# A change to a kernel

A Trainium2 kernel in raw Bass for eight cores. Each change is traced through the code before it is run; then its result is given, and at the end why.

## The reference

~~~python
import math
import jax, jax.numpy as jnp
from jax import lax
D_MODEL = 1024
BATCH = 8
SEQ = 2048
DEPTH = 2
N_A = max(1, DEPTH // 2)
N_B = DEPTH - N_A
D_CONV = D_MODEL
CONV_K = 3
N_HEADS = 16
HEAD_DIM = D_MODEL // N_HEADS
D_ATTN = N_HEADS * HEAD_DIM
Q_BLOCK = 128
EPS = 1e-6
def rmsnorm(x, g):
    xf = x.astype(jnp.float32)
    y = xf * lax.rsqrt(jnp.mean(xf * xf, axis=-1, keepdims=True) + EPS)
    return (y * g.astype(jnp.float32)).astype(x.dtype)
def modulation(c, w, b, n):
    m = jax.nn.silu(c) @ w + b
    return jnp.split(m, n, axis=-1)
def modulated_norm(x, g, shift, scale):
    return rmsnorm(x, g) * (1.0 + scale[:, None, :]) + shift[:, None, :]
def causal_dwconv(u, w):
    return lax.conv_general_dilated(
        u, w[:, None, :].astype(u.dtype), window_strides=(1,),
        padding=[(CONV_K - 1, 0)], dimension_numbers=("NWC", "WIO", "NWC"),
        feature_group_count=u.shape[-1])
def short_conv_layer(x, c, mod_w, mod_b, norm_g, w_in, conv_w, w_out):
    shift, scale, gate = modulation(c, mod_w, mod_b, 3)
    h = modulated_norm(x, norm_g, shift, scale)
    proj = h @ w_in
    b_gate, c_gate, u, z = jnp.split(proj, 4, axis=-1)
    y = b_gate * causal_dwconv(c_gate * u, conv_w)
    y = y * jax.nn.silu(z)
    return x + gate[:, None, :] * (y @ w_out)
def stick_breaking_attention(q, k, v):
    seq = q.shape[2]
    inv_sqrt_d = 1.0 / math.sqrt(q.shape[-1])
    outs = []
    for i in range(seq // Q_BLOCK):
        q0 = i * Q_BLOCK
        kend = q0 + Q_BLOCK
        qb = q[:, :, q0:kend].astype(jnp.float32)
        kb = k[:, :, :kend].astype(jnp.float32)
        vb = v[:, :, :kend]
        z = jnp.einsum('bhqd,bhkd->bhqk', qb, kb) * inv_sqrt_d
        qpos = q0 + jnp.arange(Q_BLOCK)[:, None]
        kpos = jnp.arange(kend)[None, :]
        mask = kpos < qpos
        log_beta = jax.nn.log_sigmoid(z)
        log_1m_beta = jnp.where(mask, log_beta - z, 0.0)
        suffix = lax.cumsum(log_1m_beta, axis=3, reverse=True) - log_1m_beta
        a = jnp.where(mask, jnp.exp(log_beta + suffix), 0.0)
        outs.append(jnp.einsum('bhqk,bhkd->bhqd', a.astype(vb.dtype), vb))
    return jnp.concatenate(outs, axis=2)
def split_heads(t):
    b, s, _ = t.shape
    return t.reshape(b, s, N_HEADS, HEAD_DIM).transpose(0, 2, 1, 3)
def stick_breaking_layer(x, c, k, v, mod_w, mod_b, norm_g, w_qz, w_out):
    shift, scale, gate = modulation(c, mod_w, mod_b, 3)
    h = modulated_norm(x, norm_g, shift, scale)
    proj = h @ w_qz
    q, z = jnp.split(proj, 2, axis=-1)
    o = stick_breaking_attention(split_heads(q), k, v)
    b, _, s, _ = o.shape
    o = o.transpose(0, 2, 1, 3).reshape(b, s, D_ATTN)
    o = o * jax.nn.silu(z)
    return x + gate[:, None, :] * (o @ w_out)
def setup_inputs(seed: int = 0) -> dict:
    key = jax.random.key(seed)
    ks = jax.random.split(key, 20)
    D = D_MODEL
    nrm = lambda k, shape, s: jax.random.normal(k, shape, jnp.float32) * s
    return {
        "x": nrm(ks[0], (BATCH, SEQ, D), 1.0),
        "c": nrm(ks[1], (BATCH, D), 1.0),
        "a_mod_w": nrm(ks[2], (N_A, D, 3 * D), 0.02),
        "a_mod_b": nrm(ks[3], (N_A, 3 * D), 0.01),
        "a_norm_g": 1.0 + nrm(ks[4], (N_A, D), 0.02),
        "a_w_in": nrm(ks[5], (N_A, D, 4 * D_CONV), D ** -0.5),
        "a_conv_w": nrm(ks[6], (N_A, CONV_K, D_CONV), CONV_K ** -0.5),
        "a_w_out": nrm(ks[7], (N_A, D_CONV, D), D_CONV ** -0.5),
        "kv_mod_w": nrm(ks[8], (D, 2 * D), 0.02),
        "kv_mod_b": nrm(ks[9], (2 * D,), 0.01),
        "kv_norm_g": 1.0 + nrm(ks[10], (D,), 0.02),
        "w_kv": nrm(ks[11], (D, 2 * D_ATTN), D ** -0.5),
        "b_mod_w": nrm(ks[12], (N_B, D, 3 * D), 0.02),
        "b_mod_b": nrm(ks[13], (N_B, 3 * D), 0.01),
        "b_norm_g": 1.0 + nrm(ks[14], (N_B, D), 0.02),
        "b_w_qz": nrm(ks[15], (N_B, D, 2 * D_ATTN), D ** -0.5),
        "b_w_out": nrm(ks[16], (N_B, D_ATTN, D), D_ATTN ** -0.5),
        "final_norm_g": 1.0 + nrm(ks[17], (D,), 0.02),
    }
def reference(x, c, a_mod_w, a_mod_b, a_norm_g, a_w_in, a_conv_w, a_w_out,
              kv_mod_w, kv_mod_b, kv_norm_g, w_kv,
              b_mod_w, b_mod_b, b_norm_g, b_w_qz, b_w_out, final_norm_g):
    k = v = None
    for layer in range(DEPTH):
        if layer < N_A:
            x = short_conv_layer(x, c, a_mod_w[layer], a_mod_b[layer], a_norm_g[layer],
                                 a_w_in[layer], a_conv_w[layer], a_w_out[layer])
        else:
            if layer == N_A:
                kv_shift, kv_scale = modulation(c, kv_mod_w, kv_mod_b, 2)
                hkv = modulated_norm(x, kv_norm_g, kv_shift, kv_scale)
                k_flat, v_flat = jnp.split(hkv @ w_kv, 2, axis=-1)
                k, v = split_heads(k_flat), split_heads(v_flat)
            j = layer - N_A
            x = stick_breaking_layer(x, c, k, v, b_mod_w[j], b_mod_b[j], b_norm_g[j],
                                     b_w_qz[j], b_w_out[j])
    return rmsnorm(x, final_norm_g)
~~~

## The kernel

This version passes the check below. Parts that the changes do not touch are left out, as marked.

~~~python
import contextlib
import numpy as np
import concourse.bass as bass
import concourse.mybir as mybir
from concourse.bass_utils import run_bass_kernel_spmd
F32 = mybir.dt.float32
BF16 = mybir.dt.bfloat16
AF = mybir.ActivationFunctionType
ALU = mybir.AluOpType
D = 1024
S = 2048
NB = 8
TT = 512
NTT = S // TT
EPS = 1e-6
NSTG = 6
RING = 4096
ARENA = 52336
NX, NL, NZG = 5, 3, 6
NY, NSQ = 14, 4
GMA, GMKV, GMB = 0, 8, 16
GORDER = [1, 2, 3, 0]
CHUNKS = list(range(8, 16)) + list(range(0, 8)) + list(range(16, 64))
REDUCES = {8: 4, 9: 4, 10: 4, 11: 4, 12: 3, 13: 3, 14: 3, 15: 2, 16: 4, 17: 3, 18: 3, 19: 3, 20: 4, 21: 4}
OUTS = {11: (0, 0, 3), 12: (0, 3, 6), 13: (0, 6, 8), 17: (1, 0, 3), 18: (1, 3, 6), 19: (1, 6, 8), 25: (2, 0, 3), 26: (2, 3, 6), 27: (2, 6, 8)}
NORMS = [(0, 0), (1, 0), (2, 0), (3, 0), (0, 1), (1, 1), (2, 1), (3, 1)]
SQUARES = {1: 3, 2: 11, 3: 15, 4: 18, 5: 21, 6: 28}
NORMALIZE = {7: 1, 15: 2, 22: 3}
POOL_NORMALIZE = {22: (4, 0, 3), 23: (4, 3, 6), 24: (4, 6, 8), 25: (5, 0, 3), 26: (5, 3, 6), 27: (5, 6, 8)}
def squares_in(k):
    return [(no, c) for no, k0 in SQUARES.items() for c in {0: (0, 1), 1: (2, 3, 4), 2: (5, 6, 7)}.get(k - k0, ())]
EMAX = 2.0 ** 31
ZMAX = 2.0 ** 60
class Task:
    def __init__(self, kind, jh, tt=0, jo=0, nsteps=1, bank=True, free_at=1, after=()):
        self.kind, self.jh, self.tt, self.jo = kind, jh, tt, jo
        self.nsteps, self.bank, self.free_at = nsteps, bank, free_at
        self.after, self.bankno = list(after), 7
        self.bank_free, self.at, self.done = None, {}, False
COUNTS = {
    ("prep", 0): ["prep", "prep"], ("prep", 1): ["b3", "b3", "b3"],
# ... lines 42 to 49 left out
FREED_BY = {"prep": "b3", "k": "kq", "q": "kq", "v": "vev", "z": "zb", "out": "xb", "fin": "ln"}
class Waits:
    def __init__(self, e):
        self.e, self.passed = e, {}
    def wait_ge(self, sem, value):
        if value > self.passed.get(sem.name, 0):
            self.passed[sem.name] = value
            self.e.wait_ge(sem, value)
def make_units():
    return [(jh, qt, b) for jh in range(8) for qt in range(4) for b in range(2 * qt + 1, -1, -1)]
class Plan:
    def __init__(self, units, counts):
# ... lines 62 to 66 left out
        self.queue, self.outs, self.inflight = [], [], []
# ... lines 68 to 73 left out
        for s in range(-4, n + 2):
# ... lines 75 to 89 left out
            if self.outs and self.outs[0][0] <= s:
                self.start(self.outs, s, self.early[s])
            self.advance(self.second[s])
            if self.queue and self.queue[0][0] <= s:
                self.start(self.queue, s, self.main[s])
            else:
                self.start(self.outs, s, self.main[s])
        where = self.main[n + 1]
        while self.queue or self.outs or self.inflight:
            self.start(self.outs, 10 ** 6, where)
            self.start(self.queue, 10 ** 6, where)
            self.advance(where)
    def add(self, ready, task):
        self.queue.append([ready, task])
        self.task[(task.kind, task.jh, task.tt)] = task
    def queue_pair(self, jh, ready):
        if jh == 0:
            self.add(ready, Task("prep", 0, nsteps=6))
        for tt in range(NTT):
            self.add(ready, Task("k", jh, tt, nsteps=2, after=[self.task[("prep", jh, 0)]] if tt == 0 else ()))
            self.add(ready, Task("q", jh, tt, nsteps=2))
            self.add(ready, Task("v", jh, tt, nsteps=2))
            self.add(ready, Task("z", jh, tt, nsteps=6))
        if jh + 2 < 8:
            self.add(ready, Task("load", jh + 2, bank=False))
        if jh + 1 < 8:
            self.add(ready, Task("prep", jh + 1, nsteps=6))
    def front_part(self):
        prep = self.queue.pop(0)[1]
        prep.bankno = 6
        for i in range(prep.nsteps):
            self.step(prep, i, self.front_prep)
        tasks = [t for _, t in self.queue if t.kind in "kqvz"]
        self.queue = [e for e in self.queue if e[1] not in tasks]
        sums = [Task("sum", 0, 3, jo, nsteps=4, bank=False) for jo in range(8)]
        norm = Task("norm", 0, 3, nsteps=3, bank=False)
        freed = {}
        begin = {i: [t] for i, t in enumerate(tasks[:12])}
        begin.update({14 + i: [t] for i, t in enumerate(tasks[12:])})
        for i in range(8):
            begin[i].append(sums[i])
        begin[11].append(norm)
        for i in range(24):
            self.advance(self.front)
            for t in begin.get(i, ()):
                if t.bank:
                    p = tasks.index(t)
                    t.bankno = (128 + p) % 6
                    t.bank_free = ("gemm", 128 + p - 6) if p < 6 else (FREED_BY[tasks[p - 6].kind], tasks[p - 6].at[FREED_BY[tasks[p - 6].kind]])
                self.step(t, 0, self.front)
                self.inflight.append([t, 1])
        assert not self.inflight
        self.bank_busy, self.freed = False, None
    def end_chain(self, s, jh, qt):
        if jh % 4 == 3:
            outs = [Task("out", jh // 4, qt, jo, nsteps=2) for jo in range(8)]
            self.outs += [[s + 1, t] for t in outs]
            if jh == 3 and qt == 3:
                self.outs.append([s + 1, Task("wo", 1, bank=False, after=outs)])
            if jh == 7:
                self.outs.append([s + 1, Task("fin", jh, qt, nsteps=8, free_at=4, after=outs)])
        if qt == 3 and jh + 2 < 8:
            self.queue_pair(jh + 2, s)
    def step(self, task, i, where):
        where.append((task, i))
        for name in COUNTS.get((task.kind, i), ()):
            self.cnt[name] = self.cnt.get(name, 0) + 1
            task.at[name] = self.cnt[name]
        if task.bank and i == task.free_at:
            self.freed = (FREED_BY[task.kind], task.at[FREED_BY[task.kind]])
            self.bank_busy = False
        if i == task.nsteps - 1:
            task.done = True
    def advance(self, where):
        for ent in list(self.inflight):
            self.step(ent[0], ent[1], where)
            ent[1] += 1
            if ent[0].done:
                self.inflight.remove(ent)
    def start(self, queue, s, where):
        while queue and queue[0][0] <= s:
            t = queue[0][1]
            if (t.bank and self.bank_busy) or any(not a.done for a in t.after):
                return
            queue.pop(0)
# ... lines 175 to 181 left out
    def ensure(self, keys, where):
        while not all(k in self.task and self.task[k].done for k in keys):
            self.advance(where)
            self.start(self.queue, 10 ** 6, where)
def b_is_last(unit):
    return unit[2] == 0
def build_nc():
    nc = bass.Bass("TRN2", target_bir_lowering=False, dynamic_dma_scratch_size=RING)
    dram = lambda name, shape, kind: nc.dram_tensor(name, shape, F32, kind=kind).ap()
# ... lines 191 to 197 left out
    wBo_d = dram("wBo", [8, 128, D], "ExternalInput")
    out_d = dram("outT", [128, 8, S], "ExternalOutput")
    st = contextlib.ExitStack()
    with st:
        sb = lambda name, shape, dt: st.enter_context(nc.sbuf_tensor(name, shape, dt))
# ... lines 203 to 208 left out
        wch = sb("wch_sb", [128, 2, 8, 512], BF16)
        wo = sb("wo_sb", [128, 2, D], BF16)
        cst = sb("cst_sb", [128, 3, 128], BF16)
        scratch = sb("scratch_sb", [128, ARENA], BF16)
        ps = st.enter_context(nc.psum_tensor("ps", [128, 8, 512], F32))
        def carver(at0=0):
            at = [at0]
            def carve(shape, dt):
                n = int(np.prod(shape))
                n16 = (n * (2 if dt == F32 else 1) + 15) // 16 * 16
                assert at[0] + n16 <= ARENA
                ap = scratch[:, at[0]:at[0] + n16]
                at[0] += n16
                if dt == F32:
                    ap = ap.bitcast(F32)
                ap = ap[:, 0:n]
                if len(shape) == 2:
                    ap = ap.rearrange("p (a b) -> p a b", a=shape[0])
                elif len(shape) == 3:
                    ap = ap.rearrange("p (a b c) -> p a b c", a=shape[0], b=shape[1])
                elif len(shape) == 4:
                    ap = ap.rearrange("p (a b c d) -> p a b c d", a=shape[0], b=shape[1], c=shape[2])
                return ap
            return carve
        cb_ = carver()
        zg = cb_([NZG, S], BF16)
        kT = cb_([2, S], BF16)
        qT = cb_([2, S], BF16)
        Vt = cb_([2, 16, 128], BF16)
        cb_ = carver(6 * S * 2)
        woB = cb_([2, D], BF16)
        mask = cb_([2, 256], BF16)
        Pb = cb_([2, 2, TT], BF16)
        cb_ = carver(6 * S * 2 + 6 * D)
        vbias = cb_([2, 128], F32)
        bias3 = cb_([2, 4], F32)
        nbz = cb_([2, 1], F32)
        ez = cb_([1, TT], F32)[:, 0, :]
        zb = cb_([1, TT], F32)[:, 0, :]
        Xb = cb_([NX, 2, 2, TT], BF16)
        DLb = cb_([NL, 2, TT], BF16)
        ca = carver()
        wchX = ca([6, 8, 512], BF16)
        woX = ca([6, D], BF16)
        crep = ca([1, D], F32)[:, 0, :]
        csb = ca([2, TT], F32)
        acc = csb
        szb = ca([2, TT], F32)
        bsb = ca([1, TT], F32)[:, 0, :]
        cu = ca([2, TT + 2], F32)
        carry = ca([8, 2], F32)
        bias4 = ca([8, 4], F32)
        yj = ca([NY, TT], BF16)
        sq = ca([NSQ, TT], BF16)
        rstd = ca([2, TT], F32)
        shbc = ca([8, 128], BF16)
        sqF = wch[:, 0, 0:3, :]
        rstdF = wch[:, 0, 4:8, :].rearrange("p a b -> p (a b)").bitcast(F32).rearrange("p (a b) -> p a b", a=2)
        WCH = lambda k: wch[:, k] if k < 2 else wchX[:, k - 2]
        WO = lambda k: wo[:, k] if k < 2 else woX[:, k - 2]
        buf_of = lambda i: i % NSTG if i < 36 else 4 + i % 2
        nth_of = [sum(buf_of(i2) == buf_of(i) for i2 in range(i + 1)) for i in range(64)]
        def stage(i):
            b = buf_of(i)
            if b < 4:
                return xT[:, 2 * b:2 * b + 2, 3 * TT:]
            return xn[:, 3, 4 * (b - 4):4 * (b - 3), :].rearrange("p a b -> p (a b)").bitcast(F32).rearrange("p (a b) -> p a b", a=2)
        WOB = lambda k: wo[:, k] if k < 2 else woB[:, k - 2]
        U, SL, ONES = cst[:, 0, :], cst[:, 1, :], cst[:, 2, :]
        tl = lambda t: slice(t * TT, (t + 1) * TT)
        sem = lambda name: st.enter_context(nc.semaphore(name))
        s_c, s_v = sem("s_c"), sem("s_v")
        s_x = [sem("s_x%d" % t) for t in range(NTT)]
        s_m = [sem("s_modin%d" % k) for k in range(NSTG)]
        s_w = [sem("s_w%d" % k) for k in range(8)]
        s_wo = [sem("s_wo%d" % k) for k in range(8)]
        s_wob = sem("s_wob")
        s_res = sem("s_res")
        s_cst, s_gate, s_nP, s_zc, s_zg = sem("s_cst"), sem("s_gate"), sem("s_nP"), sem("s_zc"), sem("s_zg")
        s_silc, s_sq, s_ln, s_rst = sem("s_silc"), sem("s_sq"), sem("s_ln"), sem("s_rst")
        s_csb, s_sz, s_bs, s_acc, s_halo, s_carry = (sem("s_" + k) for k in ("csb", "sz", "bs", "acc", "halo", "carry"))
        s_E, s_L, s_P = sem("s_E"), sem("s_L"), sem("s_P")
        s_kq, s_ez, s_zb, s_zl, s_zs = sem("s_kq"), sem("s_ez"), sem("s_zb"), sem("s_zl"), sem("s_zs")
        s_red, s_mod, s_der, s_nA, s_nB = sem("s_red"), sem("s_mod"), sem("s_der"), sem("s_nA"), sem("s_nB")
        s_zero, s_b4 = sem("s_zero"), sem("s_b4")
        s_cu, s_t1, s_t2, s_y, s_xa = sem("s_cu"), sem("s_t1"), sem("s_t2"), sem("s_y"), sem("s_xa")
        s_b3, s_fold, s_vev, s_xb, s_fx = sem("s_b3"), sem("s_fold"), sem("s_vev"), sem("s_xb"), sem("s_fx")
        s_min, s_M, s_F, s_T, s_D, s_A, s_oz = (sem("s_" + k) for k in ("min", "M", "F", "T", "D", "A", "oz"))
        s_st, s_prepA, s_g, s_oA = sem("s_st"), sem("s_prepA"), [sem("s_g%d" % g) for g in range(4)], sem("s_oA")
        s_prep, s_pj, s_out = sem("s_prep"), sem("s_pj"), sem("s_out")
        s_qk, s_m1, s_av = sem("s_qk"), sem("s_m1"), sem("s_av")
        freed_sem = {"b3": s_b3, "kq": s_kq, "vev": s_vev, "zb": s_zb, "xb": s_xb, "ln": s_ln}
        units = make_units()
        n = len(units)
        plan = Plan(units, {"sq": 64, "st": 64, "ln": 8, "rst": 8})
        c0_of = lambda u: max(0, 256 * (units[u][2] - 2 * units[u][1]))
        first = lambda u: units[u][2] == 2 * units[u][1] + 1
        last = lambda u: units[u][2] == 0
        masked = lambda u: units[u][2] >= 2 * units[u][1]
        m_upto = [0]
        for u in range(n):
            m_upto.append(m_upto[-1] + masked(u))
        gate = lambda jh, qt: zg[:, jh % NZG, tl(qt)]
        BG = ps[:, 7, :]
        bank = lambda t: ps[:, t.bankno, :]
        emptied = [s_csb, s_cu, s_sz, s_bs]
        def bank_emptied(w, no):
            if no >= 0:
                w.wait_ge(emptied[no % 4], no // 4 + 1)
        def normalized(w, tt):
            if tt < 2:
                w.wait_ge(s_nP, 8 * (tt + 1))
            else:
                w.wait_ge(s_nB, 8 * (tt - 1))
        def pool(e):
            w = Waits(e)
            e.memset(cst[:], 1.0).then_inc(s_cst, 1)
            w.wait_ge(s_cst, 1)
# ... lines 327 to 330 left out
            def load(src, j, dst, sem_w):
                for h in range(2):
                    e.dma_start(out=dst[:, 4 * h:4 * h + 4, :], in_=src[j, :, 4 * h:4 * h + 4, :]).then_inc(sem_w, 16)
# ... lines 334 to 341 left out
            for k in range(32):
# ... lines 343 to 345 left out
                if k in POOL_NORMALIZE:
                    no, c0, c1 = POOL_NORMALIZE[k]
                    tt = NORMS[no][0]
                    w.wait_ge(s_rst, no + 1)
                    w.wait_ge(s_g[3], 8 * (tt + 1))
                    w.wait_ge(s_xa, 8 * (tt + 1))
                    for c in range(c0, c1):
                        e.tensor_tensor(out=xn[:, tt, c, :], in0=xT[:, c, tl(tt)], in1=rstd[:, no % 2, :], op=ALU.mult).then_inc(s_nP, 1)
                if k in (25, 26):
                    w.wait_ge(s_g[3], k)
                    load(wB_d, k - 25, wch[:, k - 25], s_w[k - 25])
            def part(items):
                for t, i in items:
                    if t.kind == "load":
                        buf = t.jh % 2
                        w.wait_ge(s_pj, 16 * (t.jh - 1))
                        load(wB_d, t.jh, wch[:, buf], s_w[buf])
                    elif t.kind == "wo":
                        w.wait_ge(s_out, 32)
                        for j in range(4):
                            e.dma_start(out=WOB(j), in_=wBo_d[4 + j]).then_inc(s_wob, 16)
                    elif t.kind == "z" and i == 2:
                        w.wait_ge(s_ez, t.at["ez"])
                        e.tensor_scalar(out=ez, in0=ez, scalar1=ZMAX, scalar2=None, op0=ALU.min).then_inc(s_zc, 1)
                    elif t.kind == "z" and i == 5:
                        w.wait_ge(s_zb, t.at["zb"])
                        w.wait_ge(s_zs, t.at["zs"])
                        if t.jh >= NZG:
                            w.wait_ge(s_out, 8 * (t.tt + 1))
                        e.tensor_tensor(out=gate(t.jh, t.tt), in0=zb, in1=ez, op=ALU.mult).then_inc(s_zg, 1)
            part(plan.front)
            w.wait_ge(s_oA, 32)
            e.memset(mask, 1.0).then_inc(s_cst, 1)
            w.wait_ge(s_cst, 4)
            e.affine_select(out=mask, in_=mask, pattern=[[-1, 2], [1, 256]], compare_op=ALU.is_gt, fill=0.0, base=0,
                            channel_multiplier=-2).then_inc(s_cst, 1)
            for j in range(4):
                e.dma_start(out=WOB(j), in_=wBo_d[j]).then_inc(s_wob, 16)
            for s in range(-4, n + 2):
                part(plan.first[s])
                part(plan.early[s])
                part(plan.second[s])
                part(plan.main[s])
        def sync(e):
            w = Waits(e)
            def x_in(t):
                e.dma_start(out=xT[:, :, tl(t)], in_=xT_d[:, :, tl(t)]).then_inc(s_x[t], 16)
            e.dma_start(out=crep[:], in_=crep_d).then_inc(s_c, 16)
            e.dma_start(out=vecs[:], in_=vecs_d).then_inc(s_v, 16)
# ... lines 395 to 412 left out
            for s in range(-4, n + 2):
                for t, i in plan.first[s] + plan.second[s] + plan.main[s]:
                    if t.kind == "fin" and i == 7:
                        w.wait_ge(s_fx, t.at["fx"])
                        e.dma_start(out=out_d[:, :, tl(t.tt)], in_=xT[:, :, tl(t.tt)]).then_inc(s_res, 16)
            w.wait_ge(s_res, 16 * NTT)
        def tensor(e):
            w = Waits(e)
            def stats(no, cs, src):
                for c in cs:
                    w.wait_ge(s_sq, 8 * no + c + 1)
                    if c == 0 and no > 0:
                        w.wait_ge(s_ln, no)
                    e.matmul(ps[:, 7, :], lhsT=ONES, rhs=src[:, c % src.shape[1], :], start=(c == 0), stop=(c == 7)).then_inc(s_st, 1)
            def out_a(tt, jo):
                w.wait_ge(s_y, 8 * (tt + 1))
                if tt == 0 and jo == 0:
# ... lines 430 to 434 left out
                if 8 * tt + jo > 0:
                    w.wait_ge(s_xa, 8 * tt + jo)
                for j in range(8):
                    i = e.matmul(ps[:, 6, :], lhsT=WO(j)[:, jo * 128:(jo + 1) * 128], rhs=yj[:, (8 * tt + j) % NY, :], start=(j == 0), stop=(j == 7))
                i.then_inc(s_oA, 1)
            def prep_a(j):
                w.wait_ge(s_w[j], 32)
                w.wait_ge(s_der, 2)
                if j > 0:
                    w.wait_ge(s_b4, j)
                for g in range(4):
                    for kc in range(8):
                        i = e.matmul(ps[:, 6, g:g + 1], lhsT=WCH(j)[:, kc, g * 128:(g + 1) * 128], rhs=derb[:, kc:kc + 1],
                                     start=(kc == 0), stop=(kc == 7))
                i.then_inc(s_prepA, 1)
            def bank_free(t):
                if t.kind == "prep" and t.jh == 0:
                    w.wait_ge(s_xa, 24)
                elif t.bank_free is not None and t.bank_free[0] == "gemm":
                    bank_emptied(w, t.bank_free[1])
                elif t.bank_free is not None:
                    w.wait_ge(freed_sem[t.bank_free[0]], t.bank_free[1])
                else:
                    w.wait_ge(s_ln, 8)
            def part(items):
                for t, i in items:
                    buf = t.jh % 2
                    if i == 0 and t.bank:
                        bank_free(t)
                    if t.kind == "prep" and i == 0:
                        w.wait_ge(s_w[buf], 32 * (t.jh // 2 + 2))
                        w.wait_ge(s_der, 14)
                        for g in range(4):
                            for kc in range(8):
                                m = e.matmul(bank(t)[:, g:g + 1], lhsT=wch[:, buf, kc, g * 128:(g + 1) * 128],
                                             rhs=derb[:, (8 if g < 2 else 16) + kc:(8 if g < 2 else 16) + kc + 1],
                                             start=(kc == 0), stop=(kc == 7))
                        m.then_inc(s_prep, 1)
                        for kc in range(8):
                            m = e.matmul(bank(t)[:, 128:256], lhsT=shbc[:, kc, :], rhs=wch[:, buf, kc, 128:256], start=(kc == 0), stop=(kc == 7))
                        m.then_inc(s_prep, 1)
                    elif t.kind in ("k", "q", "z") and i == 0:
                        g = {"k": 0, "q": 2, "z": 3}[t.kind]
                        w.wait_ge(s_fold, 16 * (t.jh + 1))
                        normalized(w, t.tt)
                        for kc in range(8):
                            m = e.matmul(bank(t), lhsT=wch[:, buf, kc, g * 128:(g + 1) * 128], rhs=xn[:, t.tt, kc, :],
                                         start=(kc == 0), stop=(kc == 7))
                        m.then_inc(s_pj, 1)
                    elif t.kind == "v" and i == 0:
                        w.wait_ge(s_fold, 16 * (t.jh + 1))
                        normalized(w, t.tt)
                        for ii in range(4):
                            k0 = (ii // 2) * 256 + ii % 2
                            for kc in range(8):
                                m = e.matmul(bank(t)[:, ii * 128:(ii + 1) * 128], lhsT=xn[:, t.tt, kc, k0:k0 + 255:2],
                                             rhs=wch[:, buf, kc, 128:256], start=(kc == 0), stop=(kc == 7))
                        m.then_inc(s_pj, 1)
                    elif t.kind == "out" and i == 0:
                        w.wait_ge(s_wob, 64 * (t.jh + 1))
                        w.wait_ge(s_oz, 4 * (4 * t.jh + 3) + t.tt + 1)
                        for j in range(4):
                            m = e.matmul(bank(t), lhsT=WOB(j)[:, t.jo * 128:(t.jo + 1) * 128], rhs=gate(4 * t.jh + j, t.tt),
                                         start=(j == 0), stop=(j == 3))
                        m.then_inc(s_out, 1)
                    elif t.kind == "fin" and i in (1, 2, 3):
                        stats(8 + t.tt, {1: (0, 1, 2), 2: (3, 4, 5), 3: (6, 7)}[i], sqF)
                    elif t.kind == "sum" and i == 0:
                        out_a(3, t.jo)
                    elif t.kind == "sum" and i == 3:
                        stats(7, [t.jo], sq)
            w.wait_ge(s_cst, 3)
            stats(0, range(8), sq)
            for k in range(32):
                tt, j = k // 8, k % 8
                sums = squares_in(k - 1)
                outs = list(range(*OUTS[k][1:])) if k in OUTS else []
                if 1 <= k < 8:
                    prep_a(j)
# ... lines 514 to 536 left out
            for s in range(-4, n + 2):
# ... lines 538 to 556 left out
                if 0 <= u < n:
                    jh, qt, b = units[u]
                    if first(u) and plan.chain_of[u] > 0:
                        w.wait_ge(s_oz, plan.chain_of[u])
                    w.wait_ge(s_A, u + 1)
                    w.wait_ge(s_vev, 4 * jh + b // 2 + 1)
# ... lines 563 to 569 left out
                for par in range(2):
                    if 0 <= u < n:
                        jh, qt, b = units[u]
                        w.wait_ge(s_kq, 8 * jh + 2 * max(b // 2, qt) + 2)
                        if u > 0:
                            w.wait_ge(s_E, 2 * u - 1 + par)
# ... lines 576 to 583 left out
        def scalar(e):
            w = Waits(e)
            def squares(no, cs, dst):
                ring = dst.shape[1]
                tt, behind = NORMS[no] if no < 8 else (no - 8, 1)
                for c in cs:
                    if 8 * no + c >= ring:
                        w.wait_ge(s_st, 8 * no + c + 1 - ring if c >= ring else 8 * no)
                    if behind and no < 8:
                        w.wait_ge(s_xa, 8 * tt + c + 1)
                    e.activation(out=dst[:, c % ring, :], in_=xT[:, c, tl(tt)], func=AF.Square).then_inc(s_sq, 1)
            def rsqrt(no, r):
                w.wait_ge(s_st, 8 * (no + 1))
                if 2 <= no < 6:
                    w.wait_ge(s_nA, 8 * (no - 1))
                elif 6 <= no < 8:
                    w.wait_ge(s_nP, 8 * (no - 5))
                e.activation(out=r, in_=BG, func=AF.Ln, scale=1.0 / D, bias=EPS).then_inc(s_ln, 1)
                w.wait_ge(s_ln, no + 1)
                e.activation(out=r, in_=r, func=AF.Exp, scale=-0.5).then_inc(s_rst, 1)
# ... lines 604 to 641 left out
            def part(items):
                for t, i in items:
                    buf = t.jh % 2
                    if t.kind in ("k", "q") and i == 1:
                        g, dst = (0, kT) if t.kind == "k" else (2, qT)
                        w.wait_ge(s_pj, t.at["pj"])
                        w.wait_ge(s_b3, 3 * t.jh + 1)
                        if t.jh >= 2:
                            w.wait_ge(s_qk, 40 * (t.jh - 1))
                        e.activation(out=dst[:, buf, tl(t.tt)], in_=bank(t), func=AF.Identity, bias=bias3[:, buf, g:g + 1],
                                     scale=1.0).then_inc(s_kq, 1)
                    elif t.kind == "z" and i == 1:
                        w.wait_ge(s_pj, t.at["pj"])
                        w.wait_ge(s_b3, 3 * t.jh + 2)
                        if t.at["ez"] > 1:
                            w.wait_ge(s_zg, t.at["ez"] - 1)
                        e.activation(out=ez, in_=bank(t), func=AF.Exp, scale=-1.0, bias=nbz[:, buf, :]).then_inc(s_ez, 1)
                        e.activation(out=zb, in_=bank(t), func=AF.Identity, bias=bias3[:, buf, 3:4], scale=1.0).then_inc(s_zb, 1)
                    elif t.kind == "z" and i == 3:
                        w.wait_ge(s_zc, t.at["zc"])
                        e.activation(out=ez, in_=ez, func=AF.Ln, bias=1.0, scale=1.0).then_inc(s_zl, 1)
                    elif t.kind == "z" and i == 4:
                        w.wait_ge(s_zl, t.at["zl"])
                        e.activation(out=ez, in_=ez, func=AF.Exp, scale=-1.0).then_inc(s_zs, 1)
                    elif t.kind == "sum" and i == 2:
                        squares(7, [t.jo], sq)
                    elif t.kind == "norm" and i == 0:
                        rsqrt(7, rstd[:, 1, :])
                    elif t.kind == "fin":
                        if i == 0:
                            w.wait_ge(s_pj, 128)
                            w.wait_ge(s_xb, 32 + 8 * (t.tt + 1))
                            squares(8 + t.tt, (0, 1, 2), sqF)
                        elif i == 1:
                            squares(8 + t.tt, (3, 4, 5), sqF)
                        elif i == 2:
                            squares(8 + t.tt, (6, 7), sqF)
                        elif i == 4:
                            if t.tt >= 2:
                                w.wait_ge(s_fx, 8 * (t.tt - 1))
                            rsqrt(8 + t.tt, rstdF[:, t.tt % 2, :])
            part(plan.front)
            for s in range(-4, n + 2):
                u = s
                if 0 <= u < n:
                    c0 = c0_of(u)
                    w.wait_ge(s_m1, u + 1)
                    if u >= 2:
                        w.wait_ge(s_A, u - 1)
                    e.activation(out=Pb[:, u % 2, :, c0:TT], in_=ps[:, 4:6, c0:TT], func=AF.Exp, scale=-1.0).then_inc(s_P, 1)
                u = s + 1
                if 0 <= u < n:
                    c0 = c0_of(u)
                    w.wait_ge(s_D, u + 1)
                    e.activation(out=DLb[:, u % NL, :, c0:TT], in_=DLb[:, u % NL, :, c0:TT], func=AF.Ln, bias=1.0, scale=1.0).then_inc(s_L, 1)
                part(plan.first[s])
                part(plan.early[s])
                u = s + 3
                for par in range(2):
                    if 0 <= u < n:
                        c0 = c0_of(u)
                        w.wait_ge(s_qk, 2 * u + par + 1)
                        if u >= NX:
                            w.wait_ge(s_av, u - NX + 1)
                        e.activation(out=Xb[:, u % NX, par, :, c0:TT], in_=ps[:, 2 * par:2 * par + 2, c0:TT], func=AF.Exp,
                                     scale=0.125).then_inc(s_E, 1)
                part(plan.second[s])
                part(plan.main[s])
        def vector(e):
            w = Waits(e)
            reduced = [0]
            def reduce_mod(count):
                for i in range(reduced[0], reduced[0] + count):
                    if i == 0:
                        w.wait_ge(s_silc, 1)
                    w.wait_ge(s_m[buf_of(i)], 16 * nth_of[i])
                    e.scalar_tensor_tensor(out=stage(i), in0=stage(i), scalar=1.0, in1=crep.rearrange("p (a b) -> p a b", a=2),
                                           op0=ALU.mult, op1=ALU.mult, accum_out=mod[:, CHUNKS[i]:CHUNKS[i] + 1]).then_inc(s_red, 1)
                reduced[0] += count
            def add_bias(g0, g1):
                w.wait_ge(s_red, reduced[0])
                w.wait_ge(s_v, 16)
                e.tensor_tensor(out=mod[:, 8 * g0:8 * g1], in0=mod[:, 8 * g0:8 * g1], in1=vecs[:, 8 * g0:8 * g1], op=ALU.add).then_inc(s_mod, 1)
            def gmod(dst, scale_col, which):
                e.scalar_tensor_tensor(out=der[:, dst:dst + 8], in0=mod[:, scale_col:scale_col + 8], scalar=1.0,
                                       in1=vecs[:, 64 + 8 * which:72 + 8 * which], op0=ALU.add, op1=ALU.mult).then_inc(s_der, 1)
            def shift16(dst, shift_col):
                e.tensor_copy(out=derb[:, dst:dst + 8], in_=mod[:, shift_col:shift_col + 8]).then_inc(s_der, 1)
            def normalize_a(no, cs):
                tt = NORMS[no][0]
                w.wait_ge(s_rst, no + 1)
                w.wait_ge(s_der, 1)
                for c in cs:
                    e.scalar_tensor_tensor(out=xn[:, tt, c, :], in0=xT[:, c, tl(tt)], scalar=der[:, GMA + c:GMA + c + 1],
                                           in1=rstd[:, no % 2, :], op0=ALU.mult, op1=ALU.mult).then_inc(s_nA, 1)
            def normalize_b(no, cs):
                tt = NORMS[no][0]
                w.wait_ge(s_rst, no + 1)
                w.wait_ge(s_g[3], 8 * (tt + 1))
                w.wait_ge(s_xa, 8 * (tt + 1))
                for c in cs:
                    e.tensor_tensor(out=xn[:, tt, c, :], in0=xT[:, c, tl(tt)], in1=rstd[:, no % 2, :], op=ALU.mult).then_inc(s_nB, 1)
            def add_a(tt, jo):
                w.wait_ge(s_oA, 8 * tt + jo + 1)
                if not tt and not jo:
                    w.wait_ge(s_mod, 3)
                e.scalar_tensor_tensor(out=xT[:, jo, tl(tt)], in0=ps[:, 6, :], scalar=mod[:, 16 + jo:17 + jo],
                                       in1=xT[:, jo, tl(tt)], op0=ALU.mult, op1=ALU.add).then_inc(s_xa, 1)
            def part(items):
                for t, i in items:
                    buf = t.jh % 2
                    if t.kind == "prep" and i == 1:
                        w.wait_ge(s_prep, 2 * t.jh + 2)
                        if t.jh >= 2:
                            w.wait_ge(s_kq, 8 * (t.jh - 1))
                            w.wait_ge(s_zb, 4 * (t.jh - 1))
                            w.wait_ge(s_vev, 4 * (t.jh - 1))
                        e.tensor_copy(out=bias3[:, buf, :], in_=bank(t)[:, 0:4]).then_inc(s_b3, 1)
                        w.wait_ge(s_b3, 3 * t.jh + 1)
                        e.tensor_scalar(out=nbz[:, buf, :], in0=bias3[:, buf, 3:4], scalar1=-1.0, scalar2=None, op0=ALU.mult).then_inc(s_b3, 1)
                        e.tensor_copy(out=vbias[:, buf, :], in_=bank(t)[:, 128:256]).then_inc(s_b3, 1)
                    elif t.kind == "prep" and i in (2, 3, 4, 5):
                        w.wait_ge(s_prep, 2 * t.jh + 2)
                        for (c0, c1, gm) in ((0, 256, GMKV), (256, 512, GMB)):
                            for kc in (2 * i - 4, 2 * i - 3):
                                e.tensor_scalar(out=wch[:, buf, kc, c0:c1], in0=wch[:, buf, kc, c0:c1], scalar1=der[:, gm + kc:gm + kc + 1],
                                                scalar2=None, op0=ALU.mult).then_inc(s_fold, 1)
                    elif t.kind == "v" and i == 1:
                        w.wait_ge(s_pj, t.at["pj"])
                        w.wait_ge(s_b3, 3 * t.jh + 3)
                        if t.jh >= 2:
                            w.wait_ge(s_av, 20 * (t.jh - 1))
                        e.tensor_tensor(out=Vt[:, buf, 4 * t.tt:4 * t.tt + 4, :], in0=bank(t).rearrange("p (a b) -> p a b", a=4),
                                        in1=vbias[:, buf, None, :].to_broadcast([128, 4, 128]), op=ALU.add).then_inc(s_vev, 1)
                    elif t.kind == "sum" and i == 1:
                        add_a(3, t.jo)
                    elif t.kind == "norm" and i in (1, 2):
                        normalize_b(7, range(4 * i - 4, 4 * i))
                    elif t.kind == "out" and i == 1:
                        w.wait_ge(s_out, t.at["out"])
                        if t.jh > 0:
                            w.wait_ge(s_xb, 8 * t.tt + t.jo + 1)
                        e.scalar_tensor_tensor(out=xT[:, t.jo, tl(t.tt)], in0=bank(t), scalar=mod[:, 56 + t.jo:57 + t.jo],
                                               in1=xT[:, t.jo, tl(t.tt)], op0=ALU.mult, op1=ALU.add).then_inc(s_xb, 1)
                    elif t.kind == "fin" and i in (5, 6, 7):
                        w.wait_ge(s_rst, t.at["rst"])
                        for c in {5: (0, 1, 2), 6: (3, 4, 5), 7: (6, 7)}[i]:
                            w.wait_ge(s_sq, 8 * (9 + t.tt))
                            e.scalar_tensor_tensor(out=xT[:, c, tl(t.tt)], in0=xT[:, c, tl(t.tt)], scalar=vecs[:, 88 + c:89 + c],
                                                   in1=rstdF[:, t.tt % 2, :], op0=ALU.mult, op1=ALU.mult).then_inc(s_fx, 1)
            e.memset(carry, 0.0).then_inc(s_zero, 1)
            reduce_mod(8)
            add_bias(1, 2)
            w.wait_ge(s_mod, 1)
            gmod(GMA, 8, 0)
            w.wait_ge(s_x[0], 16)
            normalize_a(0, range(8))
# ... lines 799 to 802 left out
            for k in range(32):
                tt, j, r = k // 8, k % 8, k % 2
                w0, w1 = vecs[:, 96 + j:97 + j], vecs[:, 104 + j:105 + j]
                adds = list(range(*OUTS[k][1:])) if k in OUTS else []
                norm = list(range(8)) if k in NORMALIZE else []
                more = REDUCES.get(k, 0)
                def between(last=False):
                    if adds:
                        add_a(OUTS[k][0], adds.pop(0))
                    if norm:
                        if NORMALIZE[k] == 3:
                            w.wait_ge(s_red, 64)
                        normalize_a(NORMALIZE[k], norm[:3])
                        del norm[:3]
                    reduce_mod((more + 1) // 2 if last else more // 2)
# ... lines 818 to 830 left out
                e.scalar_tensor_tensor(out=cu[:, r, 2:TT + 2], in0=ps[:, (4 * k + 1) % 6, :], scalar=bias4[:, j, 2:3], in1=csb[:, r, :],
                                       op0=ALU.add, op1=ALU.mult).then_inc(s_cu, 1)
                between()
                w.wait_ge(s_acc, k + 1)
                w.wait_ge(s_cu, k + 1)
                w.wait_ge(s_halo, k + 1)
                e.scalar_tensor_tensor(out=acc[:, r, :], in0=cu[:, r, 1:TT + 1], scalar=w1, in1=acc[:, r, :], op0=ALU.mult,
                                       op1=ALU.add).then_inc(s_t1, 1)
                if adds or norm:
                    more, kept = 0, more
# ... lines 841 to 843 left out
                e.scalar_tensor_tensor(out=acc[:, r, :], in0=cu[:, r, 0:TT], scalar=w0, in1=acc[:, r, :], op0=ALU.mult,
                                       op1=ALU.add).then_inc(s_t2, 1)
                between(True)
                w.wait_ge(s_t2, k + 1)
# ... lines 848 to 865 left out
            for s in range(-4, n + 2):
                u = s + 2
                pair = 0 <= u < n
                if pair:
                    c0 = c0_of(u)
                    X, F = Xb[:, u % NX, :, :, c0:TT], DLb[:, u % NL, :, c0:TT]
# ... lines 872 to 877 left out
                if pair:
                    w.wait_ge(s_min, u + 1)
                    if masked(u):
                        Xd = Xb[:, u % NX, :, :, c0:c0 + 256]
                        e.tensor_tensor(out=Xd, in0=Xd, in1=mask[:, :, None, :].to_broadcast([128, 2, 2, 256]), op=ALU.mult).then_inc(s_M, 1)
                        w.wait_ge(s_M, m_upto[u + 1])
                    e.tensor_scalar(out=F, in0=X[:, 0], scalar1=1.0, scalar2=None, op0=ALU.add).then_inc(s_F, 1)
                if 0 <= s < n:
                    c0s = c0_of(s)
# ... lines 887 to 895 left out
                if pair:
                    w.wait_ge(s_T, u + 1)
                    e.tensor_tensor(out=F, in0=X[:, 1], in1=X[:, 0], op=ALU.add).then_inc(s_D, 1)
                u = s - 1
                if 0 <= u < n and last(u):
                    jh, qt, b = units[u]
                    w.wait_ge(s_av, u + 1)
                    w.wait_ge(s_zg, 4 * jh + qt + 1)
                    e.tensor_tensor(out=gate(jh, qt), in0=ps[:, 6, :], in1=gate(jh, qt), op=ALU.mult).then_inc(s_oz, 1)
        with nc.Block() as block:
            block.tensor(tensor)
# ... lines 907 to 952 left out
~~~

## The check

Each version is built for the chip and then run in the instruction-level simulator with its race detector on. The run must end, and the outputs must be finite and agree with the reference within bounds. A version can fail by a data race, a semaphore race, a deadlock, NaN or inf, wrong values, a read of memory that it has not written, or a refusal by the build. The simulator fills memory that was never written with NaN and refuses most reads of bytes that still belong to an earlier tile.

## Change 1, to the kernel above

~~~diff
--- before.py
+++ after.py
@@ -16,7 +16,7 @@
 NSTG = 6
 RING = 4096
 ARENA = 52336
-NX, NL, NZG = 5, 3, 6
+NX, NL, NZG = 5, 3, 8
 NY, NSQ = 14, 4
 GMA, GMKV, GMB = 0, 8, 16
 GORDER = [1, 2, 3, 0]
@@ -112,6 +112,8 @@
             self.add(ready, Task("z", jh, tt, nsteps=6))
         if jh + 2 < 8:
             self.add(ready, Task("load", jh + 2, bank=False))
+        elif jh == 6:
+            self.add(ready, Task("wo", jh, bank=False))
         if jh + 1 < 8:
             self.add(ready, Task("prep", jh + 1, nsteps=6))
     def front_part(self):
@@ -141,13 +143,10 @@
         assert not self.inflight
         self.bank_busy, self.freed = False, None
     def end_chain(self, s, jh, qt):
-        if jh % 4 == 3:
-            outs = [Task("out", jh // 4, qt, jo, nsteps=2) for jo in range(8)]
+        if jh == 7:
+            outs = [Task("out", jh, qt, jo, nsteps=2) for jo in range(8)]
             self.outs += [[s + 1, t] for t in outs]
-            if jh == 3 and qt == 3:
-                self.outs.append([s + 1, Task("wo", 1, bank=False, after=outs)])
-            if jh == 7:
-                self.outs.append([s + 1, Task("fin", jh, qt, nsteps=8, free_at=4, after=outs)])
+            self.outs.append([s + 1, Task("fin", jh, qt, nsteps=8, free_at=4, after=outs)])
         if qt == 3 and jh + 2 < 8:
             self.queue_pair(jh + 2, s)
     def step(self, task, i, where):
@@ -231,14 +230,11 @@
                 return ap
             return carve
         cb_ = carver()
-        zg = cb_([NZG, S], BF16)
         kT = cb_([2, S], BF16)
         qT = cb_([2, S], BF16)
         Vt = cb_([2, 16, 128], BF16)
-        cb_ = carver(6 * S * 2)
+        zg = cb_([NZG, S], BF16)
         woB = cb_([2, D], BF16)
-        mask = cb_([2, 256], BF16)
-        Pb = cb_([2, 2, TT], BF16)
         cb_ = carver(6 * S * 2 + 6 * D)
         vbias = cb_([2, 128], F32)
         bias3 = cb_([2, 4], F32)
@@ -247,6 +243,8 @@
         zb = cb_([1, TT], F32)[:, 0, :]
         Xb = cb_([NX, 2, 2, TT], BF16)
         DLb = cb_([NL, 2, TT], BF16)
+        mask = cb_([2, 256], BF16)
+        Pb = cb_([2, 2, TT], BF16)
         ca = carver()
         wchX = ca([6, 8, 512], BF16)
         woX = ca([6, D], BF16)
@@ -262,8 +260,8 @@
         sq = ca([NSQ, TT], BF16)
         rstd = ca([2, TT], F32)
         shbc = ca([8, 128], BF16)
-        sqF = wch[:, 0, 0:3, :]
-        rstdF = wch[:, 0, 4:8, :].rearrange("p a b -> p (a b)").bitcast(F32).rearrange("p (a b) -> p a b", a=2)
+        sqF = wch[:, 1, 0:3, :]
+        rstdF = wch[:, 1, 4:8, :].rearrange("p a b -> p (a b)").bitcast(F32).rearrange("p (a b) -> p a b", a=2)
         WCH = lambda k: wch[:, k] if k < 2 else wchX[:, k - 2]
         WO = lambda k: wo[:, k] if k < 2 else woX[:, k - 2]
         buf_of = lambda i: i % NSTG if i < 36 else 4 + i % 2
@@ -273,7 +271,7 @@
             if b < 4:
                 return xT[:, 2 * b:2 * b + 2, 3 * TT:]
             return xn[:, 3, 4 * (b - 4):4 * (b - 3), :].rearrange("p a b -> p (a b)").bitcast(F32).rearrange("p (a b) -> p a b", a=2)
-        WOB = lambda k: wo[:, k] if k < 2 else woB[:, k - 2]
+        WOB = lambda k: wo[:, k] if k < 2 else woB[:, k - 2] if k < 4 else wch[:, 0, 2 * k - 8:2 * k - 6, :].rearrange("p a b -> p (a b)")
         U, SL, ONES = cst[:, 0, :], cst[:, 1, :], cst[:, 2, :]
         tl = lambda t: slice(t * TT, (t + 1) * TT)
         sem = lambda name: st.enter_context(nc.semaphore(name))
@@ -308,7 +306,7 @@
         m_upto = [0]
         for u in range(n):
             m_upto.append(m_upto[-1] + masked(u))
-        gate = lambda jh, qt: zg[:, jh % NZG, tl(qt)]
+        gate = lambda jh, qt: zg[:, jh, tl(qt)]
         BG = ps[:, 7, :]
         bank = lambda t: ps[:, t.bankno, :]
         emptied = [s_csb, s_cu, s_sz, s_bs]
@@ -361,17 +359,15 @@
                         w.wait_ge(s_pj, 16 * (t.jh - 1))
                         load(wB_d, t.jh, wch[:, buf], s_w[buf])
                     elif t.kind == "wo":
-                        w.wait_ge(s_out, 32)
+                        w.wait_ge(s_pj, 16 * 7)
                         for j in range(4):
-                            e.dma_start(out=WOB(j), in_=wBo_d[4 + j]).then_inc(s_wob, 16)
+                            e.dma_start(out=WOB(4 + j), in_=wBo_d[4 + j]).then_inc(s_wob, 16)
                     elif t.kind == "z" and i == 2:
                         w.wait_ge(s_ez, t.at["ez"])
                         e.tensor_scalar(out=ez, in0=ez, scalar1=ZMAX, scalar2=None, op0=ALU.min).then_inc(s_zc, 1)
                     elif t.kind == "z" and i == 5:
                         w.wait_ge(s_zb, t.at["zb"])
                         w.wait_ge(s_zs, t.at["zs"])
-                        if t.jh >= NZG:
-                            w.wait_ge(s_out, 8 * (t.tt + 1))
                         e.tensor_tensor(out=gate(t.jh, t.tt), in0=zb, in1=ez, op=ALU.mult).then_inc(s_zg, 1)
             part(plan.front)
             w.wait_ge(s_oA, 32)
@@ -491,11 +487,11 @@
                                              rhs=wch[:, buf, kc, 128:256], start=(kc == 0), stop=(kc == 7))
                         m.then_inc(s_pj, 1)
                     elif t.kind == "out" and i == 0:
-                        w.wait_ge(s_wob, 64 * (t.jh + 1))
-                        w.wait_ge(s_oz, 4 * (4 * t.jh + 3) + t.tt + 1)
-                        for j in range(4):
-                            m = e.matmul(bank(t), lhsT=WOB(j)[:, t.jo * 128:(t.jo + 1) * 128], rhs=gate(4 * t.jh + j, t.tt),
-                                         start=(j == 0), stop=(j == 3))
+                        w.wait_ge(s_wob, 128)
+                        w.wait_ge(s_oz, 4 * 7 + t.tt + 1)
+                        for j in range(8):
+                            m = e.matmul(bank(t), lhsT=WOB(j)[:, t.jo * 128:(t.jo + 1) * 128], rhs=gate(j, t.tt),
+                                         start=(j == 0), stop=(j == 7))
                         m.then_inc(s_out, 1)
                     elif t.kind == "fin" and i in (1, 2, 3):
                         stats(8 + t.tt, {1: (0, 1, 2), 2: (3, 4, 5), 3: (6, 7)}[i], sqF)
@@ -670,7 +666,7 @@
                     elif t.kind == "fin":
                         if i == 0:
                             w.wait_ge(s_pj, 128)
-                            w.wait_ge(s_xb, 32 + 8 * (t.tt + 1))
+                            w.wait_ge(s_xb, 8 * (t.tt + 1))
                             squares(8 + t.tt, (0, 1, 2), sqF)
                         elif i == 1:
                             squares(8 + t.tt, (3, 4, 5), sqF)
@@ -779,8 +775,6 @@
                         normalize_b(7, range(4 * i - 4, 4 * i))
                     elif t.kind == "out" and i == 1:
                         w.wait_ge(s_out, t.at["out"])
-                        if t.jh > 0:
-                            w.wait_ge(s_xb, 8 * t.tt + t.jo + 1)
                         e.scalar_tensor_tensor(out=xT[:, t.jo, tl(t.tt)], in0=bank(t), scalar=mod[:, 56 + t.jo:57 + t.jo],
                                                in1=xT[:, t.jo, tl(t.tt)], op0=ALU.mult, op1=ALU.add).then_inc(s_xb, 1)
                     elif t.kind == "fin" and i in (5, 6, 7):
~~~

### Trace

1. The diff, hunk by hunk.
- `NZG` 6→8: slots of `zg`.
- `queue_pair`: a `Task("wo", 6)` sits where pair 6 has no `load` to queue.
- `end_chain`: "out" tasks exist for jh 7 only; the `jh == 3` outs and old `wo` task go.
- Arena: `kT`, `qT`, `Vt` come first, then `zg`, `woB`; `mask`, `Pb` move behind `DLb`.
- `sqF`, `rstdF`: `wch[:, 0]` to `wch[:, 1]`.
- `WOB(4..7)`: pieces of `wch[:, 0]`.
- `gate`: no modulo.
- Pool: "wo" waits `s_pj` 112 and fills `WOB(4 + j)`; z step 5 loses its `s_out` wait.
- Tensor "out": waits `s_wob` 128 and `s_oz` 29+tt, 8 matmuls.
- Scalar "fin": `s_xb` 8(tt+1). Vector "out": its `s_xb` wait is removed.

2. Space, in 2-byte elements. `kT` 0–4096, `qT` to 8192, `Vt` to 12288, `zg` 8·2048 to 28672, `woB` to 30720. The next carver starts at 24576+6144 = 30720, so the two abut. From there: `vbias` 512, `bias3` 16, `nbz` 16, `ez` 1024, `zb` 1024, `Xb` 10240, `DLb` 3072 reach 46624; `mask` reaches 47136, `Pb` 49184. The limit is 52336, so 3152 elements (6304 bytes) remain. The `assert` holds and no two late buffers overlap.

3. The front layout shares the arena: `wchX` 0–24576, `woX` 24576–30720, `crep` to 32768, `csb` 34816, `szb` 36864, `bsb` 37888, `cu` 39952, `carry` 39984, `bias4` 40048, `yj` 47216, `sq` 49264, `rstd` 51312, `shbc` 52336. `shbc` lives on through every prep; can `Pb` reach it? It ends at 49184, short of `rstd` as well.

4. New overlap: `kT`, `qT`, `Vt` now lie on `wchX[0..2]`, and `zg` of pairs 0 and 1 on `wchX[3]`. Does a write there meet a front matmul still reading `WCH(j)`? Scalar writes `kT`/`qT` after `w.wait_ge(s_pj, t.at["pj"])`, vector writes `Vt` after the same wait, and pool writes `gate` after `s_zb`/`s_zs`, which scalar produces after `s_pj`. The projection matmul is in `part(plan.front)`, whose items follow the k loop as printed. The Trainium skill's TensorE page says matmuls start and complete in program order, so an `s_pj` count covers the earlier `WCH` reads. Ordered.

5. `zg` of pairs 6 and 7 is 24576–28672, on `woX[0..3]`, which `out_a(3, jo)` reads. Pool writes those gates inside the s loop, after its own `w.wait_ge(s_oA, 32)`. Pairs 2 to 5 lie on `wchX[4..5]`, dead by step 4. `woB` at 28672 is `woX[4..5]`; its DMA is issued after that same `s_oA` wait. Closed by that line.

6. `mask` 46624–47136 lies on `yj` slots 12 (46192–46704) and 13 (46704–47216). `out_a(3, ·)` reads slots (24+j)%14 = 10, 11, 12, 13, 0, 1, 2, 3, so both are live until the last out_a. The memset follows `s_oA` ≥ 32, which is that last matmul. The vector writes to these slots (k = 26, 27) precede, through `w.wait_ge(s_y, 8 * (tt + 1))` on tensor. Safe.

7. `Pb` 47136–49184 covers the tail of `yj` slot 13 and nearly all of `sq`. Is `sq` still being read by `stats(7, …)`? Scalar writes `Pb` for u = 0 after `w.wait_ge(s_m1, u + 1)`. The name `s_m1` and its place in the s loop point to tensor; the increment itself is left out. On tensor it comes after `part(plan.front)`, where the sum step 3 reads `sq`, so by completion order those reads are over. The scalar's own squares into `sq` are behind it too, because `stats` waited for `s_sq`. `mask`'s end and `Pb`'s start touch without overlapping.

8. `WOB(4..7)`: k = 4 gives `wch[:, 0, 0:2, :]`, k = 7 gives 6:8; each is 1024 contiguous bf16, the shape of `wBo_d[4 + j]`. The source is F32, and the cast is issued from GpSimd, which the Trainium skill's DMA page requires. The lambda's chained conditional picks `woB` for 2, 3 and `wch` from 4.

9. Is `wch[:, 0]` free at that DMA? Its last weights are pair 6's. `s_pj` rises 16 per pair in queue order, so 112 means all k, q, v, z matmuls of pairs 0 to 6 are complete. Pair 7 uses buffer 1. Pair 6's DMA and its fold came before those matmuls through `s_w` and `s_fold`. Nothing refills buffer 0 later, since `load` stops at pair 7.

10. Could pool stall for ever on 112? The "wo" task follows z(6, 3) in the FIFO queue, so z(6, 3)'s step 0 is placed no later. Its matmul needs `bank_free` (v evacuated by vector), `s_fold` and `normalized`; none of these needs a pool item placed after "wo". A z(6, 2) step 5 still to come would hold back scalar's later `ez`, not that matmul. The bank-free z event is `zb` of z(6, 2), on scalar before v(6, 3) could take the bank; its `s_zg` wait names the z before it, a pool step placed earlier. No cycle appears.

11. `s_wob`: four initial DMAs give 64, four "wo" DMAs give 64 more; tensor waits 128, the whole total, so no partial increments can satisfy it. The eight `WOB` are then landed.

12. "out" at tt = 0 waits `s_oz` 29: chains count 4·jh+qt+1, so (7, 0) is the 29th; tt = 3 waits 32. Vector issues oz in chain order, so gates 0..7 of that tt are multiplied. Each gate now has its own slot and is written once, so pool's removed `s_out` wait guarded a reuse that no longer exists. The accumulation has `start` at j = 0 and `stop` at j = 7 in one bank.

13. Vector "out": the removed `s_xb` wait ordered the second residual add behind the first; only one add per (tt, jo) remains. The earlier writer of `xT` is `add_a`; scalar's squares wait `s_xa` for each slice, tensor's stats wait scalar, and vector waits `s_out`. `s_xb` totals 32, and fin's 8(tt+1) is right: tt = 0 needs 8, tt = 3 needs 32. `FREED_BY` uses task counts, so it follows along.

14. `sqF`/`rstdF` on `wch[:, 1]`: fin step 0 waits `s_pj` 128, so pair 7's reads are done. `WOB(4..7)` in `wch[:, 0]` must survive fin(0) while out(1) still reads it, and the move to buffer 1 gives exactly that. Could that 128 wait precede pair 7's projections in tensor order? Pair 7 is queued at the end of (5, 3), a full pair of 20 units before; eight outs precede fin, and the removed pair 3 outs leave less backlog. Lines of `__init__` and `start` are left out, but nothing printed delays pair 7.

15. Weighing: no fault survived. The riskiest new accesses are the "wo" DMA into `wch[:, 0]`, closed by `w.wait_ge(s_pj, 16 * 7)`, and `Pb` over `sq`, closed by `w.wait_ge(s_m1, u + 1)`. What doubt remains lies in the unseen scheduling lines. The forecast is that the version should pass.

Verdict before the run: it passes the check (chance of passing: 88 in 100).

### Result

The version passed the check. It also gave the right result on a Trainium2 chip.

## Why change 1 passed

A near version gave wrong values:

~~~text
output 0 (8, 2048, 1024): relative error 2.853e-01 (under 2e-2 is asked for); farthest at (2, 1731, 674): 2.423868179321289 for -2.1140077114105225
~~~

From that version to this one:

~~~diff
--- before.py
+++ after.py
@@ -362,5 +362,5 @@
                         w.wait_ge(s_pj, 16 * 7)
                         for j in range(4):
-                            e.dma_start(out=WOB(j), in_=wBo_d[4 + j]).then_inc(s_wob, 16)
+                            e.dma_start(out=WOB(4 + j), in_=wBo_d[4 + j]).then_inc(s_wob, 16)
                     elif t.kind == "z" and i == 2:
                         w.wait_ge(s_ez, t.at["ez"])
~~~

The place easiest to break is where the late weight pieces land. The change makes "out" one sum over all eight pairs, with `lhsT=WOB(j)` for j = 0..7 against `gate(j, t.tt)`. The first four pieces come from `out=WOB(j), in_=wBo_d[j]`. The "wo" task must put `wBo_d[4 + j]` in `WOB(4..7)`, which is `wch[:, 0]`, free once `w.wait_ge(s_pj, 16 * 7)` has passed. `out=WOB(4 + j)` does that.

The near version has `WOB(j)` there. Pieces 4 to 7 overwrite pieces 0 to 3, and `WOB(4..7)` keep what `wch[:, 0]` held last, the folded weights of pair 6. The four DMAs still add 64, so `w.wait_ge(s_wob, 128)` is met; every byte read was written, and the message reports no race. The result is finite and wrong, as its message reports: relative error 2.853e-01 against 2e-2. The message names no instruction; these lines are the only difference between the two versions.

The deciding rule is in the code: the completion count shows that four transfers landed, not in which buffers. The passing run, on simulator and chip, shows the right buffers.

The trace in hindsight. The forecast was right. Steps 8, 9 and 11 decided it: destination, free buffer, full count.

Step 4 has a false detail: `part(plan.front)`, "whose items follow the k loop as printed". For tensor that call is not printed; the left-out lines between the k loop and the s loop must hold it. Step 7 rests on the same unseen place, and on the unseen `s_m1` increment. Step 14 rests partly on the left-out lines of `__init__` and `start`. Step 12's "is written once" is true of pool alone: vector then multiplies each gate in place with `out=gate(jh, qt)`. Its conclusion, that no slot is reused by another pair, holds.

Recounted and holding: 30720 where the carvers abut, `Pb` ending at 49184 with 3152 elements left, live `yj` slots 10 to 13 and 0 to 3, 112, 128, 29 to 32. The pass settles the doubts about stalls at 112 and 128.

To carry over. When weights are split over more buffers and loaded in two batches, check that each batch's destination index matches the index the matmul reads; a semaphore total is met even if a batch lands in the wrong slots.
